# A change to a kernel

A Trainium2 kernel in Tile. Each change is traced through the code before it is run; then its result is given, and at the end why.

## The inputs

From the reference program:

~~~python
D_MODEL = 1024
BATCH = 1
SEQ = 512
DEPTH = 2
N_MIXERS = 2
HEAD_DIM = 64
ATTN_HEADS = D_MODEL // HEAD_DIM
ATTN_WIDTH = ATTN_HEADS * HEAD_DIM
DILATED_GROUPS = ((128, 1), (512, 4), (2048, 16))
N_GROUPS_A = len(DILATED_GROUPS)
ATTN_IN_COLS = 3 * N_GROUPS_A * ATTN_WIDTH + ATTN_WIDTH
REL_BUCKETS = 32
REL_MAX_DIST = 2048
SSM_WIDTH = D_MODEL
SSM_GROUP = 16
SSM_N_GROUPS = SSM_WIDTH // SSM_GROUP
SSM_STATE = 64
N_ATTN_LAYERS = (DEPTH + 1) // 2
N_SSM_LAYERS = DEPTH // 2
EPS = 1e-6
NEG = -1e30
DEPTH_2 = 4
N_MIXERS_2 = 3
N_A = (DEPTH_2 + 2) // N_MIXERS_2
N_B = (DEPTH_2 + 1) // N_MIXERS_2
N_C = DEPTH_2 // N_MIXERS_2
DA_HEADS = 8
DA_HEAD_DIM = 64
DA_QK = 2 * DA_HEADS * DA_HEAD_DIM
DA_V = DA_HEADS * 2 * DA_HEAD_DIM
HG_EXPAND = 128
HG_HEADS = D_MODEL // HG_EXPAND
HG_KDIM = HG_EXPAND
HG_VDIM = D_MODEL // HG_HEADS
HG_FDIM = HG_HEADS * HG_KDIM
HG_CHUNK = 64
SW_Q_HEADS = 16
SW_KV_HEADS = 2
SW_HEAD_DIM = 64
SW_GROUP = SW_Q_HEADS // SW_KV_HEADS
def setup_inputs(seed=0):
    out = dict(first_inputs(seed))
    for name, value in second_inputs(seed + 1).items():
        if name != "x":
            out[name + "_2"] = value
    return out
def setup_inputs(seed=0):
    import zlib
    import numpy as np
    out = dict(_drawn_inputs(seed))
    spreads = {}
    factors = {'ssm_a_re': 8.0,
     'ssm_b_glu': 8.0,
     'hg_lower_bound_2': 8.0,
     'da_subln_2': 8.0,
     'hg_gnorm_2': 8.0,
     'sw_sinks_2': 8.0}
    for name, (base, spread) in spreads.items():
        noise = np.random.default_rng([zlib.crc32(name.encode()), seed]).standard_normal(out[name].shape)
        drawn = base * np.exp(spread * noise) if base else spread * noise
        out[name] = jnp.asarray(drawn.astype(out[name].dtype))
    for name, factor in factors.items():
        out[name] = (out[name] * factor).astype(out[name].dtype)
    return out
~~~

## The kernel

This version passes the check below. Parts that the changes do not touch are left out, as marked.

~~~python
import math
from contextlib import ExitStack
from itertools import chain
import numpy as np
import concourse.bass as bass
import concourse.tile as tile
from concourse import mybir
from concourse._compat import with_exitstack
F32 = mybir.dt.float32
F32R = mybir.dt.float32r
ACTF = mybir.ActivationFunctionType
ALU = mybir.AluOpType
AX = mybir.AxisListType
P = 128
S = 512
D = 1024
TB = S // P
KT = D // P
ALPHA = 8.0 ** 0.25
BIG = 1e30
def run(steps):
    for _ in steps:
        pass
def together(active, n):
    for _ in range(n):
        for g in list(active):
            if next(g, active) is active:
                active.remove(g)
        yield
def weave(main, fill, n, of, after=0):
    i = j = 0
    for _ in main:
        i += 1
        while j < n and j * of < (i - after) * n:
            j += 1
            next(fill, None)
class Core:
    def __init__(self, ctx, tc):
        self.tc = tc
        nc = self.nc = tc.nc
        def pool(name, bufs, **k):
            return ctx.enter_context(tc.tile_pool(name=name, bufs=bufs, **k))
        PS = bass.MemoryType.PSUM
        self.const = pool("const", 1)
        self.wraw = pool("wraw", 2)
        self.whi = pool("whi", 3)
        self.wlo = pool("wlo", 3)
        self.t2p = pool("t2p", 8)
        self.gp = pool("gp", 16)
        self.pp = None
        self.sm = pool("sm", 4)
        self.dram = pool("dram", 1, space=bass.MemoryType.DRAM)
        self.ps_mm = pool("ps_mm", 3, space=PS)
        self.ps_sc = pool("ps_sc", 2, space=PS)
        self.ps_tr = pool("ps_tr", 2, space=PS)
        self.ps_av = pool("ps_av", 1, space=PS)
        self.n = 0
        ones = self.const.tile([P, P], F32, name="ones")
        self.ident = self.const.tile([P, P], F32, name="ident")
        nc.gpsimd.memset(ones, 1.0)
        nc.gpsimd.affine_select(out=self.ident, in_=ones, pattern=[[-1, P]], compare_op=ALU.is_equal,
                                fill=0.0, base=0, channel_multiplier=1)
        self.mhalf = self.const.tile([P, 4], F32, name="mhalf")
        nc.gpsimd.memset(self.mhalf, -0.5)
        self.xh = self.const.tile([P, KT, S], F32R, name="xh")
        self.xl = self.const.tile([P, KT, S], F32R, name="xl")
        self.h = None
        self.bg = None
        self.ticks = 0
        self.ahead = None
    def open_tables(self):
        self.side = ExitStack()
        self.tb = self.side.enter_context(self.tc.tile_pool(name="tb", bufs=1, side="right"))
    def close_tables(self):
        while self.bg is not None:
            self.tick()
        self.side.close()
        self.pp = self.side.enter_context(self.tc.tile_pool(name="pp", bufs=6, side="right"))
    def tb1(self, shape, name, bufs=1, tag=None):
        return self.tb.tile(shape, F32, tag=tag or name, name=self.nm(name), bufs=bufs)
    def tick(self):
        self.ticks += 1
        if self.bg is None or self.ticks <= 1:
# ... lines 84 to 86 left out
    def nm(self, s):
        self.n += 1
        return f"{s}_{self.n}"
    def g(self, shape, dt=F32, name="g", pool=None):
        return (pool or self.gp).tile(shape, dt, tag="g", name=self.nm(name))
    def t2(self, shape, dt=F32, name="t"):
        return self.t2p.tile(shape, dt, tag="t2", name=self.nm(name))
    def small(self, shape, name, bufs=None):
        return self.sm.tile(shape, F32, tag=name, name=self.nm(name), bufs=bufs)
    def psum(self, shape, pool, name="ps"):
        return pool.tile(shape, F32, tag="ps", name=self.nm(name))
    def bcast(self, vec, name="bc"):
        t = self.g([P, vec.shape[0]], name=name, pool=self.pp)
        self.nc.sync.dma_start(out=t, in_=vec.partition_broadcast(P))
        return t
    def split(self, src, hi, lo):
        self.nc.scalar.copy(hi, src)
        self.nc.vector.tensor_tensor(out=lo, in0=src, in1=hi.bitcast(F32), op=ALU.subtract)
    def chunk(self, pieces, kt, cols):
# ... lines 106 to 116 stand in the diff
        self.split(raw, hi, lo)
        return hi, lo
    def mm3(self, ps, a, b, start, stop):
        nc = self.nc
        nc.tensor.matmul(ps, lhsT=a[0], rhs=b[0], start=start, stop=False)
        nc.tensor.matmul(ps, lhsT=a[0], rhs=b[1], start=False, stop=False)
        nc.tensor.matmul(ps, lhsT=a[1], rhs=b[0], start=False, stop=stop)
    def xT(self, k, sl):
        return self.xh[:, k, sl], self.xl[:, k, sl]
    def projF(self, *a, **k):
        run(self.projF_steps(*a, **k))
    def projF_steps(self, pieces, cols, epi, X=None):
        X = X or self.xT
        wh, wl = self.chunk(pieces, KT, cols)
        for m in range(cols // P):
            ps = self.psum([P, S], self.ps_mm, "mm")
            ms = slice(m * P, m * P + P)
            for k in range(KT):
                self.mm3(ps, (wh[:, k, ms], wl[:, k, ms]), X(k, slice(0, S)), k == 0, k == KT - 1)
                if k == KT // 2 - 1:
                    yield
            epi(m, ps)
# ... lines 139 to 141 left out
    def projF_halves_steps(self, ws, epis):
        ch = [self.chunk(w if isinstance(w, list) else [w], KT, 256) for w in ws]
        pss = [[self.psum([P, S], pool, "mm") for m in range(2)] for pool in (self.ps_sc, self.ps_mm)]
        for hf in range(2):
            ts = slice(hf * 256, hf * 256 + 256)
            for c in range(2):
                for m in range(2):
                    ms = slice(m * P, m * P + P)
                    for k in range(KT):
                        self.mm3(pss[c][m][:, ts], (ch[c][0][:, k, ms], ch[c][1][:, k, ms]), self.xT(k, ts),
                                 k == 0, k == KT - 1)
# ... lines 153 to 155 left out
    def projT(self, *a):
        run(self.projT_steps(*a))
    def projT_steps(self, w, epi):
        toks = [slice(i * P, i * P + P) for i in range(TB)]
        wh, wl = self.chunk([w], KT, 256)
        for tp in range(2):
            ps = self.psum([P, 2, 256], self.ps_mm, "mm")
            for j in range(2):
                for k in range(KT):
                    self.mm3(ps[:, j, :], self.xT(k, toks[2 * tp + j]), (wh[:, k, :], wl[:, k, :]),
                             k == 0, k == KT - 1)
                if j == 0:
                    yield
            epi(tp, ps)
            yield
    def down(self, *a, **k):
        run(self.down_steps(*a, **k))
    def down_steps(self, X, w, epi):
        ch = [self.chunk([w[:, n * 512:n * 512 + 512]], 4, 512) for n in range(2)]
        for tb in range(TB):
            for n in range(2):
                ps = self.psum([P, 512], self.ps_mm, "mm")
                for k in range(4):
                    self.mm3(ps, X(k, slice(tb * P, tb * P + P)), (ch[n][0][:, k, :], ch[n][1][:, k, :]),
                             k == 0, k == 3)
                epi(tb, n, ps)
                yield
    def trans(self, out, in_):
        n = in_.shape[0]
        self.nc.tensor.transpose(out, in_, self.ident[:n, :n])
    def to_x(self, src, tb, qs=(0, 1)):
        for q in qs:
            ps = self.psum([P, 4, P], self.ps_tr, "tr")
            for j in range(4):
                k = q * 4 + j
                self.trans(ps[:, j, :], src[:, k * P:(k + 1) * P])
            sl = (slice(None), slice(q * 4, q * 4 + 4), slice(tb * P, tb * P + P))
            self.split(ps, self.xh[sl], self.xl[sl])
    def exp_ln_tables(self):
        self.tc.keep_in_program_order(self.nc.scalar.preload_act_table_set("natural_log_exp_and_others"))
    def sigmoid(self, out, x):
        A = self.nc.scalar.activation
        A(out=out, in_=x, func=ACTF.Exp, scale=-1.0)
        A(out=out, in_=out, func=ACTF.Ln, bias=1.0)
        A(out=out, in_=out, func=ACTF.Exp, scale=-1.0)
# ... lines 201 to 203 left out
    def rstd(self, out, var, eps):
        n = var.shape[1]
# ... lines 206 to 209 left out
        st = self.small([P, 2, 6], "bnst")
# ... lines 211 to 215 left out
    def mean_sq(self, x, out):
        junk = self.t2([P, 512], name="sq")
        self.nc.scalar.activation(out=junk, in_=x, func=ACTF.Square, scale=1.0 / 32, accum_out=out)
    def rms_rstd(self, x, ms=None):
        if ms is None:
            ms = self.small([P, 2], "ms")
            for c in range(2):
                self.mean_sq(x[:, c * 512:(c + 1) * 512], ms[:, c:c + 1])
        rs = self.small([P, 1], "rs")
        ve = self.small([P, 1], "ve1")
        self.nc.vector.tensor_scalar(out=ve, in0=ms[:, 0:1], scalar1=ms[:, 1:2], scalar2=1e-6, op0=ALU.add, op1=ALU.add)
        self.nc.gpsimd.tensor_tensor(out=rs, in0=ve, in1=self.mhalf[:, :1], op=ALU.pow)
        return rs
    def layer_norm(self, x, gb, bb):
        nc = self.nc
        mv = self.moments(x)
        rs = self.small([P, 1], "rs")
# ... lines 233 to 246 stand in the diff
        def epi(tb, n, ps):
            self.residual(tb, n, ps, False)
            if n == 1:
                self.layer_norm(self.h[tb], gb, bb)
# ... lines 251 to 296 stand in the diff
        nc.sync.dma_start(out=pt, in_=p.rearrange("(b p) c -> p b c", p=P))
        ph, pl = self.g([P, 2, S], F32R, "ph"), self.g([P, 2, S], F32R, "pl")
        for k in range(2):
            ps = self.psum([P, TB, P], self.ps_sc, "tr")
            for tb in range(TB):
                self.trans(ps[:, tb, :], pt[:, tb, k * P:k * P + P])
            self.split(ps.rearrange("p b t -> p (b t)"), ph[:, k, :], pl[:, k, :])
        return ph, pl
    def ple_product(self, ph, pl, w_ple):
        wh, wl = self.chunk([w_ple], 2, 1024)
        e = [self.g([P, D], name="ple") for _ in range(TB)]
        for tb in range(TB):
            ts = slice(tb * P, tb * P + P)
            for n in range(2):
                ns = slice(n * 512, n * 512 + 512)
                ps = self.psum([P, 512], self.ps_sc, "mm")
                for k in range(2):
                    self.mm3(ps, (ph[:, k, ts], pl[:, k, ts]), (wh[:, k, ns], wl[:, k, ns]), k == 0, k == 1)
                self.nc.scalar.copy(e[tb][:, ns], ps)
# ... lines 316 to 335 stand in the diff
        nc.gpsimd.memset(rb[32:33, :], 1.0)
        nc.scalar.dma_start(out=rb[0:32, :], in_=rel_bias)
        oh = self.g([33, L], name="oh")
        nc.scalar.dma_start(out=oh, in_=onehot)
        return rb, oh, L
    def bias_vectors(self, rb, oh, L):
        nc = self.nc
        v = self.g([16, L], name="bv")
        for c in range(0, L, 512):
            n = min(512, L - c)
            ps = self.psum([16, n], self.ps_av)
            nc.tensor.matmul(ps, lhsT=rb, rhs=oh[:, c:c + n], start=True, stop=True)
            nc.vector.tensor_copy(v[:, c:c + n], ps)
        d = self.dram.tile([32, 16, L], F32, name=self.nm("bvd"))
        nc.sync.dma_start(out=d.rearrange("r h l -> h r l"), in_=v[:, None, :].to_broadcast([16, 32, L]))
        return d
    def bias_tile(self, out, d, h0, nh, off, n):
        L = d.shape[2]
        src = d[0, h0:h0 + nh, 0:n]
        for a in range(0, P, 32):
            self.nc.sync.dma_start(out=out[a:a + 32], in_=bass.AP(tensor=src.tensor, offset=src.offset + off - a,
                                                                  ap=[[16 * L - 1, 32], [L, nh], [1, n]]))
    def pair_scores(self, products, bias, lo, nm, l, seed):
        nc = self.nc
        ps = self.psum([P, 2, 256], self.ps_sc, "sc")
        s = self.t2([P, 2, 256], name="s")
        for e in range(2):
            products(e, ps[:, e, :])
            nc.vector.tensor_tensor_reduce(out=s[:, e, lo:], in0=ps[:, e, :256 - lo], in1=bias[:, e, lo:], scale=1.0,
                                           scalar=seed[:, e:e + 1] if seed is not None else 3e38,
                                           op0=ALU.add, op1=ALU.min, accum_out=nm[:, e:e + 1])
            nc.scalar.activation(out=s[:, e, lo:], in_=s[:, e, lo:], func=ACTF.Exp, scale=-1.0,
                                 bias=nm[:, e:e + 1], accum_out=l[:, e:e + 1])
        return s
    def pair_turn(self, s, lo, copy):
        ps = self.psum([P, 2, 2, P], self.ps_tr, "tr")
        bs = range(lo // P, 2)
# ... lines 373 to 375 left out
        pt = self.t2([P, 2, 2, P], name="pt")
        copy(pt[:, :, lo // P:, :], ps[:, :, lo // P:, :])
        return pt
    def attend_pairs(self, n, scores, lo, values):
        s, pt = {}, {}
        for i in range(n + 2):
# ... lines 382 to 384 left out
            if 0 <= j < n:
                pt[j] = self.pair_turn(s.pop(j), lo(j), self.nc.vector.tensor_copy if j % 2 else self.nc.scalar.copy)
            j = i - 2
            if 0 <= j < n:
                values(j, pt.pop(j))
            yield
    def dilated(self, w_in, d1, g_out, rest):
# ... lines 392 to 400 left out
        def project_v(qd, g, t):
            t["v", g] = V = self.g([P, TB, 256], name="v")
            if g == 0:
                yield from self.projT_steps(col(2, 0, qd),
                                            lambda tp, ps: nc.scalar.copy(V[:, 2 * tp:2 * tp + 2, :], ps))
                return
            def epi(m, ps):
                vt = self.t2([P, 4, P], name="vt")
                nc.scalar.copy(vt, view(ps, g))
                def turn():
                    pv = self.psum([P, TB, P], self.ps_tr, "tr")
                    for r in range(4):
                        self.trans(pv[:, r, :], vt[:, r, :])
                    (nc.scalar.copy if m else nc.vector.tensor_copy)(V[:, :, m * P:m * P + P], pv)
                late.append(turn)
            yield from self.projF_steps([col(2, g, qd)], 256, epi)
        def with_late(steps):
            while True:
                n = len(late)
                if next(steps, steps) is steps:
# ... lines 421 to 423 left out
                del late[:n]
                yield
        def project_q(qd, g, t):
            t["q", g] = Q = [self.g([P, 2, S], name="q") for _ in range(2)]
# ... lines 428 to 430 left out
            def epi(m, ps):
                for e in range(2):
                    r = slice(64 * e, 64 * e + 64)
                    nc.scalar.mul(dst(Q[m][r], e, g), view(ps[r], g), -0.125)
            yield from self.projF_steps([col(0, g, qd)], 256, epi)
        def project_k(qd, g, t):
            t["k", g] = K = self.g([P, 2, S], name="k")
            yield from self.projF_steps([col(1, g, qd)], 256,
                                        lambda m, ps: nc.vector.tensor_copy(dst(K, m, g), view(ps, g)))
        def project_z(qd, t):
            t["z"] = zs = self.g([P, 2, S], name="zs")
# ... lines 442 to 446 left out
        def attend(qd, g, t):
# ... lines 448 to 453 left out
            def scores(i):
                u, m = divmod(i, 2)
                us, hs = slice(u * P, u * P + P), slice(2 * m, 2 * m + 2)
                def products(e, ps):
                    if g == 0:
                        k0 = max(0, u - 1) * P
                        nc.tensor.matmul(ps[:, :u * P + P - k0], lhsT=t["q", 0][m][:, e, us],
                                         rhs=t["k", 0][:, m, k0:u * P + P], start=True, stop=True)
                        return
                    for i in range(2):
                        nc.tensor.matmul(ps[:, i * P:i * P + P], lhsT=t["q", 1 + i][m][:, e, us],
                                         rhs=t["k", 1 + i][:, m, us], start=True, stop=True)
                return self.pair_scores(products, b[:, hs, :], lo(i), st[:, u, 0, hs], st[:, u, 1, hs], None)
            def lo(i):
                return P if g == 0 and i < 2 else 0
            def V(i, e, k):
                u, m = divmod(i, 2)
                c = slice((2 * m + e) * 64, (2 * m + e) * 64 + 64)
                return t["v", 0][:, u - 1 + k, c] if g == 0 else t["v", 1 + k][:, u, c]
            def values(i, pt):
                u, m = divmod(i, 2)
                po = self.psum([P, P], self.ps_av, "av")
                for e in range(2):
                    for k in range(lo(i) // P, 2):
                        nc.tensor.matmul(po[:, 64 * e:64 * e + 64], lhsT=pt[:, e, k, :], rhs=V(i, e, k),
                                         start=(k == lo(i) // P), stop=(k == 1))
                (nc.vector.tensor_copy if m else nc.scalar.copy)(O[:, u, m * P:m * P + P], po)
            for i, _ in enumerate(self.attend_pairs(8, scores, lo, values)):
# ... lines 482 to 484 left out
        def merge(qd, t):
            st0, st1, O0, O1, zs = t["st", 0], t["st", 1], t["O", 0], t["O", 1], t["z"]
            hi, lo = self.g([P, 2, S], F32R, "gh"), self.g([P, 2, S], F32R, "gl")
            g_out.append((hi, lo))
            sides = (st0, st1, O0), (st1, st0, O1)
            x8s = []
            for i, (st, other, O) in enumerate(sides):
                ps = self.psum([8, 4, P], self.ps_av, "x8")
                for u in range(TB):
                    self.trans(ps[:, u, :], other[:, u, :, :].rearrange("p a h -> p (a h)"))
                x8 = self.t2([8, S], name="x8")
# ... lines 496 to 500 left out
                x8s.append(x8)
                yield
            for x8, (st, other, O) in zip(x8s, sides):
                po = self.psum([P, TB, 2, 4], self.ps_av, "xo")
# ... lines 505 to 509 left out
                nc.vector.tensor_tensor(out=e[:, 0], in0=mn, in1=st[:, :, 0, :], op=ALU.subtract)
                nc.vector.tensor_tensor(out=e[:, 1], in0=mn, in1=po[:, :, 0, :], op=ALU.subtract)
                nc.scalar.activation(out=e, in_=e, func=ACTF.Exp)
# ... lines 513 to 523 left out
            for m in range(2):
                ms = slice(m * P, m * P + P)
                p0 = self.psum([P, TB, P], self.ps_tr, "tr")
                p1 = self.psum([P, TB, P], self.ps_tr, "tr")
# ... lines 528 to 531 left out
                t = self.t2([P, S])
# ... lines 533 to 536 left out
                self.split(t, hi[:, m, :], lo[:, m, :])
# ... lines 538 to 542 left out
        for qd in range(4):
            nxt = {}
# ... lines 545 to 547 left out
            for n in "qkv":
                del now[n, 0]
# ... lines 550 to 562 left out
    def mixer_a(self, x, pre_g, post_g, w_in, w_out, bias, next_g, spill=None, next_w=None):
        nc = self.nc
        bias = self.bias_operands(*bias)
        gb = self.load_h(x, nc.sync, pre_g)
        for tb in range(TB):
# ... lines 568 to 572 left out
        G = []
# ... lines 574 to 579 left out
        for tb in range(TB):
# ... lines 581 to 584 left out
    def out_proj_rms(self, G, w, post_g, x, next_g, spill=None, next_w=None):
# ... lines 586 to 588 left out
        for st in range(2):
            if st == 1:
                gb = self.bcast(post_g)
                nb = self.bcast(next_g) if next_g is not None else None
                self.load_h(x, nc.gpsimd, pool=self.pp if nb is None else None)
            def epi(tb, n, ps):
                sl = slice(n * 512, n * 512 + 512)
                if st == 0:
                    nc.scalar.copy(y[tb][:, sl], ps)
                    return
                nc.vector.tensor_tensor(out=y[tb][:, sl], in0=y[tb][:, sl], in1=ps, op=ALU.add)
                if n == 0:
                    ms[tb] = self.small([P, 2], "ms")
                self.mean_sq(y[tb][:, sl], ms[tb][:, n:n + 1])
                if n == 0:
                    return
                rs = self.rms_rstd(y[tb], ms[tb])
                h = self.h[tb]
                nc.vector.scalar_tensor_tensor(out=y[tb], in0=y[tb], scalar=rs, in1=gb, op0=ALU.mult, op1=ALU.mult)
                nc.vector.tensor_tensor(out=h, in0=h, in1=y[tb], op=ALU.add)
                if nb is None:
                    self.to_x(h, tb)
                    return
                if spill is not None:
                    nc.gpsimd.dma_start(out=spill[tb * P:tb * P + P], in_=h)
                rs = self.rms_rstd(h)
                nc.vector.scalar_tensor_tensor(out=y[tb], in0=h, scalar=rs, in1=nb, op0=ALU.mult, op1=ALU.mult)
                self.to_x(y[tb], tb)
# ... lines 617 to 622 left out
    def diff_attention(self, w_in, lam, subln, d2, lam_init, g_out, rest):
# ... lines 624 to 635 left out
        sub = self.small([P, 128], "sub", 1)
        nc.gpsimd.dma_start(out=sub, in_=subln.partition_broadcast(P))
        nc.vector.tensor_scalar(out=sub, in0=sub, scalar1=1.0 - lam_init, scalar2=None, op0=ALU.mult)
        def project(qd, out):
            cs = lambda i, n: w_in[:, i * 1024 + qd * 256 + n.start:i * 1024 + qd * 256 + n.stop]
# ... lines 641 to 643 left out
            for m in range(2):
# ... lines 645 to 647 left out
                epi = lambda i, ps: (self.pack_k(ps, kh, kl) if i else self.pack_q(ps, q))
# ... lines 649 to 651 left out
        def scores(bt, Q, Kh, Kl, V, u, m):
            nk = u * P + P
            nm, l = self.small([P, 2], "nm"), self.small([P, 2], "l")
# ... lines 655 to 690 left out
        def attend(qd, qkv):
            late, ots = {}, {}
            for i in range(8 + 3):
# ... lines 694 to 704 left out
                if i >= 4 and i % 2 == 0:
                    m, w = divmod(i // 2 - 2, 2)
                    ts = slice(256 * w, 256 * w + 256)
# ... lines 708 to 711 left out
        ps = self.psum([P, 2, P], self.ps_tr, "tr")
# ... lines 713 to 731 left out
        self.nc.tensor.matmul(ps, lhsT=q, rhs=kh[:, ks], start=True, stop=False)
        self.nc.tensor.matmul(ps, lhsT=q, rhs=kl[:, ks], start=False, stop=True)
    def heads_by_quarters(self, project, attend, rest, n, period, tail, after):
        qkv, active = [], []
        run(project(0, qkv))
        for qd in range(4):
            nxt = []
# ... lines 739 to 746 left out
    def swa(self, w_in, sinks, d2, g_out, rest):
        nc = self.nc
        ns = self.small([P, 16], "ns", 1)
        nc.gpsimd.dma_start(out=ns, in_=sinks.partition_broadcast(P))
        nc.vector.tensor_scalar(out=ns, in0=ns, scalar1=-1.0, scalar2=None, op0=ALU.mult)
        V = self.g([P, TB, P], name="v")
# ... lines 753 to 760 left out
        k0, k1 = w_in[:, 1024:1088], w_in[:, 1088:1152]
# ... lines 762 to 773 left out
        def attend(qd, bq):
# ... lines 775 to 777 left out
            def scores(i):
# ... lines 779 to 782 left out
                nm, l, es = (self.small([P, 2], n) for n in ("nm", "l", "es"))
# ... lines 784 to 795 left out
            def lo(i):
                return P if i < 2 else 0
            def values(i, pt):
# ... lines 799 to 806 left out
                if m == 1:
                    us = slice(u * P, u * P + P)
# ... lines 809 to 819 left out
        ps = self.psum([P, 4, 8], self.ps_av, "lb")
# ... lines 821 to 837 left out
    def hgrn(self, w_in, gnorm, lower, masks, g_out, rest):
# ... lines 839 to 848 left out
        def project(qd, out):
            cs = lambda i: w_in[:, i * 1024 + qd * 256:i * 1024 + qd * 256 + 256]
            q, k, G, V = (self.g([P, 2, S], name=n) for n in "qkGv")
            sg = self.g([P, 2, S], name="sg", pool=self.pp)
# ... lines 853 to 871 left out
        def attend(qd, t):
            q, k, G, V, sg = t
# ... lines 874 to 881 left out
    def hgrn_head(self, q, k, G, V, sg, gn, mk, out_h, out_l):
# ... lines 883 to 886 left out
        def prepare(i):
            h = 64 >> i
            U = self.t2([P, S], name="U")
# ... lines 890 to 908 left out
        U = prepare(0)
        ps = self.psum([P, TB, P], self.ps_sc, "lv")
        for u in range(TB):
            us = slice(u * P, u * P + P)
# ... lines 913 to 915 left out
        for i in range(1, 7):
            U, last = prepare(i), U
# ... lines 918 to 962 left out
        ps = self.psum([P, TB, P], self.ps_tr, "tr")
# ... lines 964 to 973 left out
        V = self.nc.vector
        V.tensor_tensor(out=outr, in0=ar, in1=br, op=ALU.mult)
        V.tensor_tensor(out=t, in0=ai, in1=bi, op=ALU.mult)
        V.tensor_tensor(out=outr, in0=outr, in1=t, op=ALU.subtract)
        V.tensor_tensor(out=outi, in0=ar, in1=bi, op=ALU.mult)
        V.tensor_tensor(out=t, in0=ai, in1=br, op=ALU.mult)
        V.tensor_tensor(out=outi, in0=outi, in1=t, op=ALU.add)
    def s5_tables(self, T, a_re, a_im, log_dt, b_re, b_im, c_re, c_im, d_skip):
        nc = self.nc
        V = nc.vector
        NG, NA, W = 64, 9, 7
        T.update({n: self.dram.tile(s, F32, name="s5" + n) for n, s in (
# ... lines 986 to 988 left out
        are, aim, dt, x = sc("are"), sc("aim"), sc("dt"), sc("ax")
# ... lines 990 to 993 left out
        V.tensor_scalar(out=nsgn, in0=sgn, scalar1=-1.0, scalar2=None, op0=ALU.mult)
        for src, dst in ((a_re, are), (a_im, aim)):
# ... lines 996 to 1003 left out
        V.tensor_tensor(out=x, in0=are, in1=dt, op=ALU.mult)
# ... lines 1005 to 1011 left out
        cs = [1 / 6227020800, -1 / 39916800, 1 / 362880, -1 / 5040, 1 / 120, -1 / 6]
# ... lines 1013 to 1051 left out
        V.tensor_tensor(out=den, in0=are, in1=are, op=ALU.mult)
        V.tensor_tensor(out=t1, in0=aim, in1=aim, op=ALU.mult)
        V.tensor_tensor(out=den, in0=den, in1=t1, op=ALU.add)
        V.reciprocal(out=den, in_=den)
        V.tensor_tensor(out=fr, in0=PI[:, 1, :], in1=aim, op=ALU.mult)
        V.scalar_tensor_tensor(out=t1, in0=PR[:, 1, :], scalar=-1.0, in1=are, op0=ALU.add, op1=ALU.mult)
        V.tensor_tensor(out=fr, in0=fr, in1=t1, op=ALU.add)
        V.tensor_tensor(out=fr, in0=fr, in1=den, op=ALU.mult)
        V.tensor_tensor(out=fi, in0=PI[:, 1, :], in1=are, op=ALU.mult)
        V.scalar_tensor_tensor(out=t1, in0=PR[:, 1, :], scalar=-1.0, in1=aim, op0=ALU.add, op1=ALU.mult)
        V.tensor_tensor(out=fi, in0=fi, in1=t1, op=ALU.subtract)
        V.tensor_tensor(out=fi, in0=fi, in1=den, op=ALU.mult)
        V.tensor_scalar(out=fi, in0=fi, scalar1=sgn, scalar2=None, op0=ALU.mult)
        eye = sc("eye", 32)
        V.tensor_reduce(out=eye, in_=self.ident.rearrange("p (j c) -> p c j", c=32), axis=AX.X, op=ALU.add)
# ... lines 1067 to 1073 left out
        def load(ft):
            gs = slice(8 * ft, 8 * ft + 8)
            b, cn = self.tb1([P, 8, 16], "b", 2), self.tb1([P, P], "cn", 2)
            for i, src in enumerate((b_re, b_im)):
                nc.sync.dma_start(out=b[64 * i:64 * i + 64], in_=src[gs].rearrange("g p c -> p g c"))
            for i, src in enumerate((c_re, c_im)):
                nc.sync.dma_start(out=cn[:, 64 * i:64 * i + 64], in_=src[gs].rearrange("g c p -> (g c) p"))
            return b, cn
        def prepare(ft, b, cn):
            bx = self.tb1([P, 3, 8, 16], "bx")
            bs, bb, bbs = (bx[:, i] for i in range(3))
            cx = self.tb1([P, 2, P], "cx")
            ps = self.psum([P, P], self.ps_av, "cT")
# ... lines 1087 to 1091 left out
            V.tensor_tensor(out=bb, in0=b, in1=bc(fr), op=ALU.mult)
            V.tensor_tensor(out=bs, in0=bs, in1=bc(fi), op=ALU.mult)
            V.tensor_tensor(out=bb, in0=bb, in1=bs, op=ALU.add)
            self.swap_halves(bbs, bb)
            V.tensor_scalar(out=bbs, in0=bbs, scalar1=sgn, scalar2=None, op0=ALU.mult)
            cg, cw = (cx[:, i].rearrange("p (g c) -> p g c", c=16) for i in range(2))
            return cg, cw, bb, bbs, bx
        def pair(ft, hf, cg, cw, bb, bbs):
            hs = slice(2 * hf, 2 * hf + 2)
            ws = slice(8 * ft + 2 * hf, 8 * ft + 2 * hf + 2)
            co, ck, t = (self.tb1([P, 2, 8, 16], "w", W) for _ in range(3))
            a, w = outer(cg[:, hs, :], PR[:, 1:9, ws])
            V.tensor_tensor(out=co, in0=a, in1=w, op=ALU.mult)
            a, w = outer(cw[:, hs, :], PI[:, 1:9, ws])
            V.tensor_tensor(out=t, in0=a, in1=w, op=ALU.mult)
            V.tensor_tensor(out=co, in0=co, in1=t, op=ALU.subtract)
            cp = t.rearrange("p g t c -> p g (t c)").rearrange("p g (c t) -> p g c t", t=8)
            nc.gpsimd.tensor_copy(cp.rearrange("p g c t -> p g t c"), co)
            nc.sync.dma_start(out=T["mo"][ft][:, hs, :], in_=cp.rearrange("p g c t -> p g (c t)"))
            V.tensor_copy(ck[:, :, 0, :], cg[:, hs, :])
            V.tensor_copy(ck[:, :, 1:8, :], co[:, :, 0:7, :])
            bt, t = (self.tb1([P, 2, 8, 16], "w", W) for _ in range(2))
            a, w = outer(bb[:, hs, :], PR[:, 0:8, ws])
            V.tensor_tensor(out=bt, in0=a, in1=w, op=ALU.mult)
            a, w = outer(bbs[:, hs, :], PI[:, 0:8, ws])
# ... lines 1117 to 1119 left out
        def turned(ft, hf, bt):
            ps = self.psum([P, 2, P], self.ps_tr, "tr")
# ... lines 1122 to 1125 left out
            nc.sync.dma_start(out=T["mi"][ft][:, 2 * hf:2 * hf + 2, :].rearrange("(c t) g x -> t c (g x)", t=8),
                              in_=mi.rearrange("p g x -> p (g x)"))
        def within(ft, qd, bx, cks):
            ps = self.psum([P, P], self.ps_av, "kt")
# ... lines 1130 to 1139 left out
            for g in range(4):
                src = kp[32 * g:32 * g + 16, 0:P]
                nc.sync.dma_start(out=T["w"][ft][:, 4 * qd + g, :].rearrange("(c i) x -> c i x", c=16),
                                  in_=bass.AP(tensor=src.tensor, offset=src.offset,
                                              ap=[src.ap[0], [16, 8], src.ap[1]]))
        def rotations(ft, hf):
            ws = slice(8 * ft + 4 * hf, 8 * ft + 4 * hf + 4)
            ct, st, t = (self.tb1([P, 4, 64], "w", W) for _ in range(3))
            V.memset(ct[:, :, 0:1], 1.0)
            V.memset(st[:, :, 0:1], 0.0)
            for j in range(6):
                n = 1 << j
                ab = [v[:, 3 + j, ws].rearrange("p (g o) -> p g o", o=1).to_broadcast([P, 4, n]) for v in (AC, AS)]
# ... lines 1153 to 1155 left out
            for n, v in (("ct", ct), ("st", st)):
                nc.sync.dma_start(out=T[n][ft][:, 256 * hf:256 * hf + 256], in_=v.rearrange("p g k -> p (g k)"))
        loaded = load(0)
        yield
        for ft in range(8):
            cg, cw, bb, bbs, bx = prepare(ft, *loaded)
            if ft < 7:
                loaded = load(ft + 1)
            cks = []
            for hf in range(4):
                ck, bt = pair(ft, hf, cg, cw, bb, bbs)
                cks.append(ck)
# ... lines 1168 to 1174 left out
    def s5(self, w_in, w_glu, b_glu, T):
        nc = self.nc
        V = nc.vector
# ... lines 1178 to 1184 left out
        def load_a(ft):
            mi, cs = self.g([P, 8, P], name="mi"), self.g([P, 2, 8, 64], name="cs")
            nc.sync.dma_start(out=mi, in_=T["mi"][ft])
            for i, n in enumerate(("ct", "st")):
                nc.sync.dma_start(out=fl(cs[:, i]), in_=T[n][ft])
            par_a[ft] = mi, cs[:, 0], cs[:, 1]
        def load_b(ft):
            w, mo = (self.g([P, 8, P], name=n, pool=self.pp) for n in ("w", "mo"))
            nc.sync.dma_start(out=w, in_=T["w"][ft])
            nc.sync.dma_start(out=mo, in_=T["mo"][ft])
            par_b[ft] = w, mo
        def turn_w(ft):
            w, mo = par_b[ft]
            wt = self.g([P, 8, 16, 8], name="wt", pool=self.pp)
            nc.gpsimd.tensor_copy(wt.rearrange("p g c s -> p g s c"), w.rearrange("p g (s c) -> p g s c", c=16))
            par_b[ft] = wt.rearrange("p g c s -> p g (c s)"), mo
        def store_u(ft, ps):
            us = self.t2([P, 8, 64], name="us")
            nc.scalar.copy(us[:, ::-1, :], ps.rearrange("p (k s) -> p s k", s=8))
            nc.scalar.dma_start(out=ud[ft], in_=us)
# ... lines 1205 to 1209 left out
        def states(ft):
            mi, ct, st = par_a.pop(ft)
            u, f = uf[ft][:, 0], uf[ft][:, 1]
            rt = self.t2([P, 8, 64], name="rt")
            nc.gpsimd.tensor_copy(rt, T["r8"][:, 8 * ft:8 * ft + 8].rearrange("p (g o) -> p g o", o=1)
                                  .to_broadcast([P, 8, 64]))
            nc.gpsimd.memset(rt[:, :, 0:1], 0.0)
            pf = self.psum([P, 8, 64], self.ps_sc, "f")
            for g in range(8):
                nc.tensor.matmul(pf[:, g, :], lhsT=mi[:, g, :], rhs=u[:, g, :], start=True, stop=True)
            fs = self.t2([P, 8, 64], name="fs")
# ... lines 1221 to 1225 left out
            fs = self.t2([P, 8, 64], name="fs")
# ... lines 1227 to 1229 left out
            V.tensor_tensor(out=f, in0=f, in1=fs, op=ALU.subtract)
        def outputs(ft):
            w, mo = par_b.pop(ft)
            t = uf.pop(ft)
            py = self.psum([P, 8, 64], self.ps_sc, "y")
# ... lines 1235 to 1237 left out
            ys = self.t2([P, 8, 64], name="ys")
            nc.scalar.copy(ys, py)
            nc.scalar.dma_start(out=by_chunk(yd[ft]), in_=ys)
            yts[ft] = yt = self.t2([P, 8, 64], name="yt")
            nc.sync.dma_start(out=yt, in_=yd[ft])
        def gelu(ft):
            if ft % 2 == 0:
                G[ft // 2] = self.g([P, 2, S], F32R, "gh"), self.g([P, 2, S], F32R, "gl")
            yt = fl(yts.pop(ft))
            nc.scalar.activation(out=yt, in_=yt, func=ACTF.Gelu_apprx_tanh)
            self.split(yt, *(t[:, ft % 2, :] for t in G[ft // 2]))
        def gate(z, ps):
            if z % 2 == 0:
                zs[z // 2] = self.g([P, 2, S], name="zs")
            nc.scalar.activation(out=zs[z // 2][:, z % 2, :].rearrange("p (s k) -> p s k", k=64),
                                 in_=ps.rearrange("p (k s) -> p s k", s=8), func=ACTF.Silu)
        tiles = 0, 1, 8, 9, 2, 3, 4, 5, 6, 7, 10, 11, 12, 13, 14, 15
# ... lines 1255 to 1262 left out
        def slot(n, ps):
            if tiles[n] < 8:
                store_u(tiles[n], ps)
            else:
                gate(tiles[n] - 8, ps)
            stage_work(n)
        wc = [w_in[:, c * P:c * P + 256] for c in tiles[::2]]
        first = self.projF_halves_steps(wc[:2], [lambda m, ps: slot(m, ps), lambda m, ps: slot(2 + m, ps)])
        next(first)
        stage_work(-1)
        run(first)
        for c in range(2, 8):
            self.projF([wc[c]], 256, lambda m, ps: slot(2 * c + m, ps))
        def glu(ft, ps):
            sg = self.t2([P, S], name="sg")
            nc.scalar.activation(out=sg, in_=ps, func=ACTF.Sigmoid, bias=bg[:, ft:ft + 1])
            y = self.t2([P, S], name="y")
            gh, gl = (t[:, ft % 2, :].bitcast(F32) for t in G[ft // 2])
            V.tensor_tensor(out=y, in0=gh, in1=gl, op=ALU.add)
            V.tensor_tensor(out=y, in0=y, in1=sg, op=ALU.mult)
            V.tensor_tensor(out=sg.rearrange("p (k s) -> p s k", s=8), in0=y.rearrange("p (s k) -> p s k", k=64),
                            in1=zs[ft // 2][:, ft % 2, :].rearrange("p (s k) -> p s k", k=64), op=ALU.mult)
# ... lines 1285 to 1290 stand in the diff
        h = 64 >> i
        for s in range(128):
            if s % (2 * h) < h:
                b = s // (2 * h)
                out[s, i, b * h:b * h + h] = 1
    return out
def buckets(dist, max_dist):
    n = np.maximum(dist, 1).astype(np.float32)
    large = 16 + (np.log(n / np.float32(16)) / np.float32(math.log(max_dist / 16)) * np.float32(16)).astype(np.int32)
    return np.where(dist < 16, np.maximum(dist, 0), np.minimum(large, 31))
# ... lines 1301 to 1321 left out
def blocks(ctx: ExitStack, tc: tile.TileContext, a: dict, out: bass.AP):
# ... lines 1323 to 1326 left out
    T = {}
    c.bg = c.s5_tables(T, *[a["ssm_" + n][0] for n in (
        "a_re", "a_im", "log_dt", "b_re", "b_im", "c_re", "c_im", "d")])
    x1 = c.dram.tile([S, D], F32, name="x1")
    c.mixer_a(a["x"][0], a["attn_pre_norm"][0], a["attn_post_norm"][0], a["attn_w_in"][0], a["attn_w_out"][0],
              (a["rel_bias"], a["oh1"], 896), a["ssm_pre_norm"][0], x1, a["ssm_w_in"][0][:, 0:256])
    c.s5(a["ssm_w_in"][0], a["ssm_w_glu"][0], a["ssm_b_glu"][0], T)
    d2 = c.bias_vectors(*c.bias_operands(a["rel_bias_2"], a["oh2"], 1024))
    run(c.out_proj_rms(c.xT, a["ssm_w_out"][0], a["ssm_post_norm"][0], x1, None))
    for i in range(4):
        G = c.pairs()
        j = i // 3
        kind = ("da", "hg", "sw")[i % 3]
        rest = c.out_proj(c.of_pairs(G), a[f"{kind}_w_out_2"][j], a["ln_g_2"][i, 0], a["ln_b_2"][i, 0])
        if i % 3 == 0:
            c.diff_attention(a["da_w_in_2"][j], a["da_lambda_2"][j], a["da_subln_2"][j], d2,
                             0.8 - 0.6 * math.exp(-0.3 * i), G, rest)
        elif i % 3 == 1:
            c.hgrn(a["hg_w_in_2"][j], a["hg_gnorm_2"][j], a["hg_lower_bound_2"], a["lmask"], G, rest)
# ... lines 1346 to 1353 stand in the diff
        "ssm_b_glu", "ssm_w_out", "ssm_post_norm", "p_2", "rel_bias_2", "hg_lower_bound_2", "da_w_in_2",
        "da_lambda_2", "da_subln_2", "da_w_out_2", "hg_w_in_2", "hg_gnorm_2", "hg_w_out_2", "sw_w_in_2",
        "sw_sinks_2", "sw_w_out_2", "ln_g_2", "ln_b_2", "w_up_2", "w_down_2", "w_ple_2", "w_ple_gate_2"]
def kernel(**inputs):
    import concourse.bacc as _bacc
    from concourse.bass_utils import run_bass_kernel_spmd as _run
    nc = _bacc.Bacc("TRN2", target_bir_lowering=False, num_devices=1)
    arrays, aps = {}, {}
    for name, a in [(n, inputs[n]) for n in _INS] + list(constants().items()):
        a = np.ascontiguousarray(a)
        arrays[f"in_{name}_dram"] = a
        aps[name] = nc.dram_tensor(f"in_{name}_dram", a.shape, mybir.dt.from_np(a.dtype), kind="ExternalInput").ap()
    out = nc.dram_tensor("out_0_dram", (1, S, D), F32, kind="ExternalOutput").ap()
# ... lines 1367 to 1370 left out
~~~

## The check

Each version is built for the chip and then run in the instruction-level simulator with its race detector on. The run must end, and the outputs must be finite and agree with the reference within bounds. A version can fail by a data race, a semaphore race, a deadlock, NaN or inf, wrong values, a read of memory that it has not written, or a refusal by the build. The simulator fills memory that was never written with NaN and refuses most reads of bytes that still belong to an earlier tile. Tile gives a tile its slot at its first write; tiles of one tag take their slots in the order in which the code first writes them, while other ready work may be reordered; a deadlock over slots is found when the kernel is built. The race detector takes semaphore waits and drains, with what follows from them, as order. Queue order serves between TensorE's matmuls and transposes, except in the row-tile case below; on another engine it does not order a compute instruction's write after an earlier compute instruction's read, whatever the distance. It also counts as data races, when nothing orders them, two engines on one PSUM bank and 32-partition quadrant, reads included; two matmuls from different row tiles of one tiling mode into one bank and quadrant; and two Pool instructions in which different Q7 cores both read or both write the same 16 partitions, the cores being counted from each operand's start partition. A wait on an engine's compute instruction covers its earlier compute instructions. Most reads of SBUF or PSUM bytes last written under another tensor's name are refused, padding included.

## Change 1, to the kernel above

~~~diff
--- before.py
+++ after.py
@@ -106,11 +106,13 @@
         if self.ahead is not None:
             ready, self.ahead = self.ahead, None
             return ready
+        return self.chunk_of([w.rearrange("(k p) c -> p k c", p=P) for w in pieces], kt, cols)
+    def chunk_of(self, pieces, kt, cols):
         raw = self.wraw.tile([P, kt, cols], F32, tag="w", name=self.nm("wr"))
         c = 0
         for w in pieces:
-            n = w.shape[1]
-            self.nc.sync.dma_start(out=raw[:, :, c:c + n], in_=w.rearrange("(k p) c -> p k c", p=P))
+            n = w.shape[2]
+            self.nc.sync.dma_start(out=raw[:, :, c:c + n], in_=w)
             c += n
         hi = self.whi.tile([P, kt, cols], F32R, tag="w", name=self.nm("wh"))
         lo = self.wlo.tile([P, kt, cols], F32R, tag="w", name=self.nm("wl"))
@@ -233,14 +235,12 @@
         self.rstd(rs, mv[:, 1:2], 1e-5)
         nc.vector.scalar_tensor_tensor(out=x, in0=x, scalar=mv[:, 0:1], in1=gb, op0=ALU.subtract, op1=ALU.mult)
         nc.vector.scalar_tensor_tensor(out=x, in0=x, scalar=rs, in1=bb, op0=ALU.mult, op1=ALU.add)
-    def residual(self, tb, n, ps, first):
-        sl = slice(n * 512, n * 512 + 512)
-        h = self.h[tb]
+    def residual(self, tb, n, ps, first, sign=ALU.add):
+        h = self.h[tb][:, n * 512:n * 512 + 512]
         if first:
-            self.nc.vector.scalar_tensor_tensor(out=h[:, sl], in0=h[:, sl], scalar=ALPHA, in1=ps,
-                                                op0=ALU.mult, op1=ALU.add)
+            self.nc.vector.scalar_tensor_tensor(out=h, in0=h, scalar=ALPHA, in1=ps, op0=ALU.mult, op1=sign)
         else:
-            self.nc.vector.tensor_tensor(out=h[:, sl], in0=h[:, sl], in1=ps, op=ALU.add)
+            self.nc.vector.tensor_tensor(out=h, in0=h, in1=ps, op=sign)
     def out_proj(self, G, w, ln_g, ln_b):
         yield from self.down_steps(G, w[0:512], lambda tb, n, ps: self.residual(tb, n, ps, True))
         gb, bb = self.bcast(ln_g, "lng"), self.bcast(ln_b, "lnb")
@@ -251,46 +251,84 @@
                 self.to_x(self.h[tb], tb)
         yield from self.down_steps(lambda k, ts: G(4 + k, ts), w[512:], epi)
     def ffn(self, w_up, w_down, ln_g, ln_b, p, w_ple):
-        nc = self.nc
         us = {}
-        def up(st):
+        def up(st, between=None):
             us[st] = []
             def epi(m, ps):
                 if m == 0:
-                    us[st].append((self.g([P, 2, S], F32R, "uh"), self.g([P, 2, S], F32R, "ul")))
+                    us[st].append(self.g([P, 2, S], name="u"))
                 r = self.t2([P, S])
-                nc.scalar.activation(out=r, in_=ps, func=ACTF.Relu)
-                u = self.t2([P, S])
-                nc.vector.tensor_tensor(out=u, in0=r, in1=r, op=ALU.mult)
-                self.split(u, us[st][-1][0][:, m, :], us[st][-1][1][:, m, :])
+                self.nc.scalar.activation(out=r, in_=ps, func=ACTF.Relu)
+                self.nc.scalar.activation(out=us[st][-1][:, m, :], in_=r, func=ACTF.Square)
             ws = [w_up[:, st * 512 + c * 256:st * 512 + c * 256 + 256] for c in range(2)]
             if st == 0:
                 self.projF_halves(ws, [epi, epi])
             else:
-                for w in ws:
+                for c, w in enumerate(ws):
                     self.projF([w], 256, epi)
-        def down(st, done=None):
-            def epi(tb, n, ps):
-                self.residual(tb, n, ps, st == 0)
-                if done and n == 1:
-                    done(tb)
-            self.down(lambda k, ts: (us[st][k // 2][0][:, k % 2, ts], us[st][k // 2][1][:, k % 2, ts]),
-                      w_down[st * 512:st * 512 + 512], epi)
-            del us[st]
-        up(0)
-        for st in range(1, 8):
-            up(st)
-            down(st - 1)
-        pp = self.ple_prepare(p)
-        gb, bb = self.bcast(ln_g, "lng"), self.bcast(ln_b, "lnb")
+                    if c == 0 and between is not None:
+                        between()
         def done(tb):
             self.layer_norm(self.h[tb], gb, bb)
-            if tb:
-                self.to_x(self.h[tb - 1], tb - 1)
-        down(7, done)
-        e = self.ple_product(*pp, w_ple)
-        self.to_x(self.h[3], 3)
-        return e
+            self.to_x(self.h[tb], tb)
+        for j in range(4):
+            b = DownWeights(self, w_down[j * 1024:j * 1024 + 1024])
+            up(2 * j)
+            up(2 * j + 1, b.begin)
+            if j == 3:
+                pp = self.ple_prepare(p)
+                gb, bb = self.bcast(ln_g, "lng"), self.bcast(ln_b, "lnb")
+            self.down_block(us.pop(2 * j), us.pop(2 * j + 1), b, j == 0, done if j == 3 else None)
+        return self.ple_product(*pp, w_ple), lambda: [done(tb) for tb in (2, 3)]
+    def down_block(self, k1, k2, b, first, done):
+        nc = self.nc
+        V = nc.vector
+        T = [slice(0, 256), slice(256, 512)]
+        def part(k, t):
+            return [x[:, :, T[t]] for x in k]
+        def mix(f):
+            t = self.g([P, 4, 256], name="s")
+            for i in range(2):
+                f(t[:, 2 * i:2 * i + 2, :], i)
+            return [t[:, 0:2, :], t[:, 2:4, :]]
+        def operand(src):
+            hi, lo = self.g([P, 4, 256], F32R, "ah"), self.g([P, 4, 256], F32R, "al")
+            for i in range(2):
+                self.split(src[i], hi[:, 2 * i:2 * i + 2, :], lo[:, 2 * i:2 * i + 2, :])
+            return hi, lo
+        touched = set()
+        def add(tb, n, ps, sign=ALU.add):
+            self.residual(tb, n, ps, first and (tb, n) not in touched, sign)
+            touched.add((tb, n))
+        def product(a, w, ps, more, epi):
+            for i in range(2):
+                for k in range(4):
+                    x = tuple(t[:, k, i * P:i * P + P] for t in a)
+                    self.mm3(ps[i], x, (w[0][:, k, :], w[1][:, k, :]), k == 0 and not more, k == 3)
+                epi(i, ps[i])
+        banks = lambda pool: [self.psum([P, 512], pool, "mm") for _ in range(2)]
+        sub = ALU.subtract
+        a11, a12, a21, a22 = part(k1, 0), part(k2, 0), part(k1, 1), part(k2, 1)
+        s1 = mix(lambda t, i: V.tensor_tensor(out=t, in0=a22[i], in1=a21[i], op=sub))
+        s3 = mix(lambda t, i: V.tensor_tensor(out=t, in0=a11[i], in1=a21[i], op=sub))
+        X = banks(self.ps_sc)
+        product(operand(a11), b.take("11"), X, False, lambda i, ps: add(i, 0, ps))
+        s2 = mix(lambda t, i: V.scalar_tensor_tensor(out=t, in0=s3[i], scalar=-1.0, in1=a22[i], op0=ALU.mult, op1=sub))
+        product(operand(a12), b.take("21"), banks(self.ps_mm), False, lambda i, ps: add(i, 0, ps))
+        s4 = mix(lambda t, i: V.scalar_tensor_tensor(out=t, in0=a12[i], scalar=-1.0, in1=s2[i], op0=ALU.mult, op1=sub))
+        Y = banks(self.ps_mm)
+        product(operand(s1), b.take("11+12"), Y, False, lambda i, ps: add(2 + i, 1, ps, sub))
+        product(operand(s4), b.take("22"), Y, True, lambda i, ps: add(i, 1, ps, sub))
+        def u2(i, ps):
+            add(i, 1, ps, sub)
+            add(2 + i, 0, ps)
+            add(2 + i, 1, ps, sub)
+            if done:
+                done(i)
+        product(operand(s2), b.take("11+12+22"), X, True, u2)
+        Z = banks(self.ps_mm)
+        product(operand(s3), b.take("22+12"), Z, False, lambda i, ps: add(2 + i, 1, ps, sub))
+        product(operand(a22), b.take("11+12+22+21"), Z, True, lambda i, ps: add(2 + i, 0, ps))
     def ple_prepare(self, p):
         nc = self.nc
         pt = self.g([P, TB, 256], name="p")
@@ -316,20 +354,24 @@
         return e
     def ple(self, e, w_gate, last, out=None):
         nc = self.nc
-        for c in range(4):
-            cs = slice(c * 256, c * 256 + 256)
-            def epi(tp, ps):
-                for j in range(2):
-                    tb = 2 * tp + j
-                    sg = self.t2([P, 256])
-                    nc.scalar.activation(out=sg, in_=ps[:, j, :], func=ACTF.Sigmoid)
-                    nc.vector.tensor_tensor(out=sg, in0=sg, in1=e[tb][:, cs], op=ALU.mult)
-                    nc.vector.tensor_tensor(out=self.h[tb][:, cs], in0=self.h[tb][:, cs], in1=sg, op=ALU.add)
-                    if last:
-                        nc.sync.dma_start(out=out[tb * P:tb * P + P, cs], in_=self.h[tb][:, cs])
-                    elif c == 3:
-                        self.to_x(self.h[tb], tb)
-            self.projT(w_gate[:, cs], epi)
+        for n in range(2):
+            ns = slice(n * 512, n * 512 + 512)
+            ch = [self.chunk([w_gate[r * 512:r * 512 + 512, ns]], 4, 512) for r in range(2)]
+            for tb in range(TB):
+                ps = self.psum([P, 512], self.ps_mm, "mm")
+                for k in range(KT):
+                    hi, lo = ch[k // 4]
+                    self.mm3(ps, self.xT(k, slice(tb * P, tb * P + P)), (hi[:, k % 4, :], lo[:, k % 4, :]),
+                             k == 0, k == KT - 1)
+                sg = self.t2([P, 512])
+                h = self.h[tb][:, ns]
+                nc.scalar.activation(out=sg, in_=ps, func=ACTF.Sigmoid)
+                nc.vector.tensor_tensor(out=sg, in0=sg, in1=e[tb][:, ns], op=ALU.mult)
+                nc.vector.tensor_tensor(out=h, in0=h, in1=sg, op=ALU.add)
+                if last:
+                    nc.sync.dma_start(out=out[tb * P:tb * P + P, ns], in_=h)
+                elif n == 1:
+                    self.to_x(self.h[tb], tb)
     def bias_operands(self, rel_bias, onehot, L):
         nc = self.nc
         rb = self.small([33, 16], "rb", 1)
@@ -1285,6 +1327,37 @@
             self.split(sg, self.xh[:, ft, :], self.xl[:, ft, :])
         for c in range(4):
             self.projF([w_glu[:, c * 256:c * 256 + 256]], 256, lambda m, ps: glu(2 * c + m, ps), X=self.of_pairs(G))
+class DownWeights:
+    def __init__(self, core, w):
+        self.core = core
+        self.part = {f"{r + 1}{c + 1}": w[r * 512:r * 512 + 512, c * 512:c * 512 + 512].rearrange("(k p) c -> p k c", p=P)
+                     for r in range(2) for c in range(2)}
+        self.raw = {"11": self.load("11"), "22": self.load("22")}
+        self.split = {}
+    def load(self, name):
+        tiles = [self.core.g([P, 2, 512], name="wq", pool=self.core.pp) for _ in range(2)]
+        for i, t in enumerate(tiles):
+            self.core.nc.sync.dma_start(out=t, in_=self.part[name][:, 2 * i:2 * i + 2, :])
+        return tiles
+    def begin(self):
+        self.split["11"] = self.take("11")
+    def take(self, name):
+        if name in self.split:
+            return self.split.pop(name)
+        c = self.core
+        if name == "21":
+            return c.chunk_of([self.part["21"]], 4, 512)
+        hi = c.whi.tile([P, 4, 512], F32R, tag="w", name=c.nm("wh"))
+        lo = c.wlo.tile([P, 4, 512], F32R, tag="w", name=c.nm("wl"))
+        tiles = self.raw.pop(name)
+        for i, t in enumerate(tiles):
+            c.split(t, hi[:, 2 * i:2 * i + 2, :], lo[:, 2 * i:2 * i + 2, :])
+        nxt = {"11": "12", "11+12": "22", "11+12+22": "21", "22": "12"}.get(name)
+        if nxt:
+            for i, t in enumerate(tiles):
+                c.nc.gpsimd.dma_start(out=t, in_=self.part[nxt][:, 2 * i:2 * i + 2, :], accum_op=ALU.add)
+            self.raw[name + "+" + nxt] = tiles
+        return hi, lo
 def level_masks():
     out = np.zeros((128, 7, 64), np.float32)
     for i in range(7):
@@ -1346,8 +1419,9 @@
         else:
             c.swa(a["sw_w_in_2"][j], a["sw_sinks_2"][j], d2, G, rest)
         run(rest)
-        e = c.ffn(a["w_up_2"][i], a["w_down_2"][i], a["ln_g_2"][i, 1], a["ln_b_2"][i, 1],
-                  a["p_2"][i, 0], a["w_ple_2"][i])
+        e, norms = c.ffn(a["w_up_2"][i], a["w_down_2"][i], a["ln_g_2"][i, 1], a["ln_b_2"][i, 1],
+                         a["p_2"][i, 0], a["w_ple_2"][i])
+        norms()
         c.ple(e, a["w_ple_gate_2"][i], i == 3, out[0])
 _INS = ["x", "rel_bias", "attn_pre_norm", "attn_w_in", "attn_w_out", "attn_post_norm", "ssm_pre_norm", "ssm_w_in",
         "ssm_a_re", "ssm_a_im", "ssm_log_dt", "ssm_b_re", "ssm_b_im", "ssm_c_re", "ssm_c_im", "ssm_d", "ssm_w_glu",
~~~

### Trace

**Step 1. Inventory.**
- `chunk` now calls `chunk_of` with pre-arranged views. Same `wraw`/`whi`/`wlo` tags, `n = w.shape[2]`.
- `residual` gains `sign`.
- `ffn`: `u` is kept as plain F32 `[P, 2, S]` in `gp`. Four blocks of 1024 rows go through `down_block`. It returns `e` and a lambda.
- `down_block`: seven products; `X` in `ps_sc`; a scratch pair, `Y` and `Z` in `ps_mm`; mixes and operands in `gp`.
- `ple`: 512-column chunks with one `ps_mm` bank per token block.
- `DownWeights`: four `[P, 2, 512]` F32 tiles in `core.pp`, updated by accumulating Pool DMAs.
- `blocks`: unpacks `e, norms` and calls `norms()`.

**Step 2. `chunk_of`.** A piece `[1024, 256]` rearranges to `[128, 8, 256]`, so `shape[2]` is 256. `w_ple` gives `[128, 2, 1024]`, and `ple` and "21" give `[128, 4, 512]`. The free sizes are 8 KiB in every case, so the `w` slots do not grow.

**Step 3. Is the seven-product algebra right?** The code has s1 = a22−a21, s3 = a11−a21, s2 = −s3−a22 = a21−a11−a22, and s4 = −a12−s2 = a11−a12−a21+a22.
- X first holds a11·b11 and then adds s2·(b11+b12+b22).
- C12 receives −(P5+P3) and −X. The b11 coefficient is a22−a21+a11+a21−a11−a22 = 0, b12 leaves a11, and b22 leaves a12. This is right.
- C21 receives X, then Z = s3(b22+b12)+a22(b11+b12+b22+b21). b11 leaves a21, b21 leaves a22, and b12 and b22 cancel.
- C22 receives −P5, −X and −P7. b12 leaves a21 and b22 leaves a22.
- C11 is a11b11+a12b21.

The values are right.

**Step 4. ALPHA.** With j = 0 the first touch of (0,0) comes in P1, of (2,1) in P5 with `sub`, of (0,1) after P3, and of (2,0) in `u2`. Each is scaled once, because `touched.add` follows. h·ALPHA − ps is the order that `op1=sign` gives.

**Step 5. Can a PSUM bank be read and then continued?** `X` is read by VectorE after P1. It then resumes with `start = k == 0 and not more`, which is False. The Trainium skill's PSUM page says that bits stay set until another `first_mm` in that bank and quadrant, that `last_mm` changes nothing, and that a synchronised mid-group read is allowed. Nothing else in the block takes `ps_sc`, whose two slots are X[0] and X[1]. `ps_mm` has three slots: the scratch pair takes 0 and 1, Y takes 2 and 0, and Z takes 1 and 2. Each earlier tile is finished with by then. By that page the accumulation holds on the chip.

**Step 6. Weight names.** `begin` runs `take("11")`: it splits, adds "12", and stores "11+12".
- `take("11")` returns the saved split, and "21" is loaded whole.
- "11+12" adds "22".
- "22" adds "12" and becomes "22+12".
- "11+12+22" adds "21".
- The last two have no `nxt`.

Every key exists when popped. The accumulate is issued from `nc.gpsimd`, the software path, which the DMA page of the Trainium skill requires. It rewrites a tile after `c.split` reads it, and both accesses are visible to Tile.

**Step 7. Is `gp` large enough?** For j = 3 there are four `u` tiles, `ph`/`pl` and at times `pt`, then s1, s3, s2 and up to two operand pairs. That is 14, below 16, if the residual stream is elsewhere. Where it lives therefore matters.

**Step 8. Where is `h`?** Before the four layers, the call is `run(c.out_proj_rms(c.xT, ..., x1, None))`. With `next_g` None, `nb` is None, so `self.load_h(x, nc.gpsimd, pool=self.pp if nb is None else None)` passes `pp`. The body of `load_h` is left out. The call passes no vector to broadcast, so the visible purpose of `pool` is the four `[P, D]` tiles of `self.h`.
- The rest of the code agrees. In `hgrn`, q, k, G and V take four `gp` tiles per quarter, two quarters may be live, and six output tiles can exist by the third. That is 14, so four more for `h` would pass 16.
- `sg`, one per quarter, is put in `pp`, which fits as 4 + 2.
- `h` is updated in place by `residual`, `layer_norm` and `ple`, so those slots stay held to the last layer's output DMAs.

**Step 9. Count `pp`.** `close_tables` opens it as `bufs=6`, and every `g` tile shares tag "g". Nothing in the diff alters this. Old use inside `ffn` was 4 for `h` plus `lng` and `lnb`, exactly 6.

Now, in layer i = 0, j = 0, `DownWeights.__init__` runs `load("11")` and `load("22")`, two tiles each. At best `lng`/`lnb` of `out_proj` are dead, leaving two free slots.
- The "11" tiles take slots 5 and 6.
- The first "22" tile is the eldest waiting, and all six slots are held.

**Step 10. Can a holder leave first?** The `h` slots need every later layer. The "11" pair is last read by the split in `take("11+12+22+21")`, the final weight of the block. Before it in `whi` and `wlo` first-write order stands the hi/lo of `take("22")`, whose split reads the unloaded "22" tiles. The following matmuls into `Y`, `X` and `Z` also come after it. So the "22" load waits for a "11" slot, and that slot's release waits for work behind the "22" load. The cycle closes at the first block.

**Step 11. Does j = 3 matter?** There `bcast` adds two more, 4 + 4 + 2 = 10 against 6. It is a later instance of the same shortage.

**Step 12. Remaining places.** In `ple`, `ch` holds two of three `whi`/`wlo` slots; the next `n`'s first chunk can take the third, and its second waits until reads of a `ch` chunk end, so it rotates. `to_x` at n = 1 for block tb rewrites only token columns tb, already read by that block's matmuls. `done(0)` and `done(1)` run after C11 and C12 are complete, and no `up` reads `xh` afterwards. `norms()` covers 2 and 3 before `ple`. These places hold.

**Step 13. Weighing.** The arithmetic and DMA ordering trace clean, and no operand looks refusable. The forecast rests on `pp`: four resident `h` tiles and four raw weight tiles in six slots, with a circular wait that no schedule avoids. The one reservation is that the body of `load_h` is not printed. The build should report a slot deadlock before any simulation.

Verdict before the run: it deadlocks (chance of passing: 8 in 100).

### Result

The version deadlocked.

~~~text
DeadlockException: Deadlock detected!
Tile wq_2106_11610 (needed by I-11612, InstDMACopy from kernel.py::1340) is waiting for a slot of tag 'g' of pool 'pp' (bufs=6); all of that tag's slots are held by h_1447_8709, h_1448_8710, h_1449_8711, h_1450_8712, wq_2104_11606, wq_2105_11607.
Tile wr_2201_12394 (needed by I-12395, InstDMACopy from kernel.py::115) is waiting for a slot of tag 'w' of pool 'wraw' (bufs=2); all of that tag's slots are held by wr_2185_12268, wr_2193_12331.
If the tiles on a line above must be live at the same time, raise bufs= for their tag or give some of them another tag.
  line 1441, in kernel: with tile.TileContext(nc) as tc:
~~~

## Why change 1 failed

Another version passed the same check. Against the failing version:

~~~diff
--- before.py
+++ after.py
@@ -286,11 +286,10 @@
         T = [slice(0, 256), slice(256, 512)]
         def part(k, t):
             return [x[:, :, T[t]] for x in k]
-        def mix(f):
-            t = self.g([P, 4, 256], name="s")
+        def mix(out, f):
             for i in range(2):
-                f(t[:, 2 * i:2 * i + 2, :], i)
-            return [t[:, 0:2, :], t[:, 2:4, :]]
+                f(out[i], i)
+            return out
         def operand(src):
             hi, lo = self.g([P, 4, 256], F32R, "ah"), self.g([P, 4, 256], F32R, "al")
             for i in range(2):
@@ -300,35 +299,34 @@
         def add(tb, n, ps, sign=ALU.add):
             self.residual(tb, n, ps, first and (tb, n) not in touched, sign)
             touched.add((tb, n))
-        def product(a, w, ps, more, epi):
+        def product(a, w, pool, to, after=None):
             for i in range(2):
+                ps = self.psum([P, 512], pool, "mm")
                 for k in range(4):
                     x = tuple(t[:, k, i * P:i * P + P] for t in a)
-                    self.mm3(ps[i], x, (w[0][:, k, :], w[1][:, k, :]), k == 0 and not more, k == 3)
-                epi(i, ps[i])
-        banks = lambda pool: [self.psum([P, 512], pool, "mm") for _ in range(2)]
+                    self.mm3(ps, x, (w[0][:, k, :], w[1][:, k, :]), k == 0, k == 3)
+                for r, n, sign in to:
+                    add(2 * r + i, n, ps, sign)
+                if after:
+                    after(i)
         sub = ALU.subtract
         a11, a12, a21, a22 = part(k1, 0), part(k2, 0), part(k1, 1), part(k2, 1)
-        s1 = mix(lambda t, i: V.tensor_tensor(out=t, in0=a22[i], in1=a21[i], op=sub))
-        s3 = mix(lambda t, i: V.tensor_tensor(out=t, in0=a11[i], in1=a21[i], op=sub))
-        X = banks(self.ps_sc)
-        product(operand(a11), b.take("11"), X, False, lambda i, ps: add(i, 0, ps))
-        s2 = mix(lambda t, i: V.scalar_tensor_tensor(out=t, in0=s3[i], scalar=-1.0, in1=a22[i], op0=ALU.mult, op1=sub))
-        product(operand(a12), b.take("21"), banks(self.ps_mm), False, lambda i, ps: add(i, 0, ps))
-        s4 = mix(lambda t, i: V.scalar_tensor_tensor(out=t, in0=a12[i], scalar=-1.0, in1=s2[i], op0=ALU.mult, op1=sub))
-        Y = banks(self.ps_mm)
-        product(operand(s1), b.take("11+12"), Y, False, lambda i, ps: add(2 + i, 1, ps, sub))
-        product(operand(s4), b.take("22"), Y, True, lambda i, ps: add(i, 1, ps, sub))
-        def u2(i, ps):
-            add(i, 1, ps, sub)
-            add(2 + i, 0, ps)
-            add(2 + i, 1, ps, sub)
-            if done:
-                done(i)
-        product(operand(s2), b.take("11+12+22"), X, True, u2)
-        Z = banks(self.ps_mm)
-        product(operand(s3), b.take("22+12"), Z, False, lambda i, ps: add(2 + i, 1, ps, sub))
-        product(operand(a22), b.take("11+12+22+21"), Z, True, lambda i, ps: add(2 + i, 0, ps))
+        t = self.g([P, 4, 256], name="s")
+        s1 = mix([t[:, 0:2, :], t[:, 2:4, :]],
+                 lambda o, i: V.tensor_tensor(out=o, in0=a22[i], in1=a21[i], op=sub))
+        even, odd, plus = self.ps_sc, self.ps_mm, ALU.add
+        product(operand(a11), b.take("11"), even, [(0, 0, plus), (0, 1, sub), (1, 0, plus), (1, 1, sub)])
+        s3 = mix(a21, lambda o, i: V.tensor_tensor(out=o, in0=a11[i], in1=a21[i], op=sub))
+        s2 = mix(a11, lambda o, i: V.scalar_tensor_tensor(out=o, in0=s3[i], scalar=-1.0, in1=a22[i],
+                                                          op0=ALU.mult, op1=sub))
+        product(operand(a12), b.take("21"), odd, [(0, 0, plus)])
+        s4 = mix(a12, lambda o, i: V.scalar_tensor_tensor(out=o, in0=a12[i], scalar=-1.0, in1=s2[i],
+                                                          op0=ALU.mult, op1=sub))
+        product(operand(s1), b.take("11+12"), even, [(0, 1, sub), (1, 1, sub)])
+        product(operand(s4), b.take("22"), odd, [(0, 1, sub)])
+        product(operand(s2), b.take("11+12+22"), even, [(0, 1, sub), (1, 0, plus), (1, 1, sub)], done)
+        product(operand(s3), b.take("22+12"), odd, [(1, 1, sub), (1, 0, plus)])
+        product(operand(a22), b.take("11+12+22+21"), odd, [(1, 0, plus)])
     def ple_prepare(self, p):
         nc = self.nc
         pt = self.g([P, TB, 256], name="p")
@@ -1335,7 +1333,7 @@
         self.raw = {"11": self.load("11"), "22": self.load("22")}
         self.split = {}
     def load(self, name):
-        tiles = [self.core.g([P, 2, 512], name="wq", pool=self.core.pp) for _ in range(2)]
+        tiles = [self.core.g([P, 2, 512], name="wq") for _ in range(2)]
         for i, t in enumerate(tiles):
             self.core.nc.sync.dma_start(out=t, in_=self.part[name][:, 2 * i:2 * i + 2, :])
         return tiles
~~~

The rule, from Tile's slot scheme and the message: a tag never holds more live tiles than `bufs`. Pool `pp` has six slots of tag 'g'. The message shows `h_1447_8709` to `h_1450_8712` in four. `self.raw = {"11": self.load("11"), "22": self.load("22")}` wants four more through `pool=self.core.pp`: `wq_2104` and `wq_2105` fill the last two, and `wq_2106`, the first "22" tile, waits. 4 + 4 = 8 against 6.

Neither group can leave. `h` lives on through the layers. The "11" pair carries the running sums "11+12", "11+12+22" and "11+12+22+21". The `hi` and `lo` of "11+12+22" are first written after those of `take("22")`, whose split needs the missing pair. The cycle therefore closes in the first block. The `wraw` line, `wr_2201` behind `wr_2185` and `wr_2193`, is likely a consequence.

The third hunk removes the shortage by dropping `pool=self.core.pp`, so the four go to `gp`. The first two make room there: `mix` writes over `a21`, `a11` and `a12`, leaving one "s" tile instead of four. At j = 3 that gives at most 4 u + 2 for `ph`/`pl` + 1 s + 4 wq + 4 operand = 15 of 16 once `pt` is dead; with four "s" tiles the two `u` tiles of `k1` would have had their last read before `s4` is written, so it would be 2 + 2 + 4 + 4 + 4 = 16, with no slot to spare. This is a cure.

On a chip. The build stops while the instructions are being ordered, so no program exists and nothing reaches a chip.

The trace in hindsight. The forecast was right. Steps 9 and 10 decided it, and the message names the same holders and the same waiting tile.

Step 7 is false: "s1, s3, s2 and up to two operand pairs. That is 14". `s4` is written before `operand(s1)`, so four mixes are live, while the two `u` tiles of `k1` have had their last read by then, in `s3` and `operand(a11)`: 2 + 3 + 4 + 4 = 13 even with `pt` counted, still under 16.

Step 8 rested on the left-out body of `load_h` and on an inferred tally for `hgrn`; the message settles that `h` sits in `pp`. It also settles that two slots were free when "11" loaded.

The second shortage, of step 11, 4 + 4 + 2 = 10 against 6, is gone in the passing version: `h` and the two broadcast tiles make 6.

To carry over. When a change puts new long-lived tiles into a pool whose tiles share one tag, add them to the tiles already resident in it, and check whether any holder's last read comes after work that needs the waiting tile.
